# A change to a kernel

A Trainium2 kernel in Tile. Each change is traced through the code before it is run; then its result is given, and at the end why.

## The inputs

From the reference program:

~~~python
D_MODEL = 1024
BATCH = 1
SEQ = 512
DEPTH = 2
HEAD_DIM = 64
A_HEADS = 16
A_WIDTH = A_HEADS * HEAD_DIM
DILATED_PAIRS = ((128, 1), (512, 4), (2048, 16))
B_HEADS = D_MODEL // (2 * HEAD_DIM)
B_QK_WIDTH = 2 * B_HEADS * HEAD_DIM
B_V_DIM = 2 * HEAD_DIM
B_WIDTH = B_HEADS * B_V_DIM
IN_WIDTHS = (A_WIDTH, A_WIDTH, A_WIDTH, A_WIDTH,
             B_QK_WIDTH, B_QK_WIDTH, B_WIDTH, B_WIDTH,
             D_MODEL, D_MODEL)
IN_TOTAL = sum(IN_WIDTHS)
ROPE_THETA = 500000.0
ROPE_DIM = HEAD_DIM // 4
Q_BLOCK = 128
RMS_EPS = 1e-6
SUBLN_EPS = 1e-5
NEG = -1e30
kernel_name = 'hybrid_dilated_diff_gated_trunk'
_drawn_inputs = setup_inputs
def setup_inputs(seed: int = 0) -> dict:
    key = jax.random.key(seed)
    ks = jax.random.split(key, 16)
    f32 = jnp.float32
    x = jax.random.normal(ks[0], (BATCH, SEQ, D_MODEL), f32)
    norm_w = 1.0 + 0.02 * jax.random.normal(ks[1], (DEPTH, D_MODEL), f32)
    w_in = jax.random.normal(ks[2], (DEPTH, D_MODEL, IN_TOTAL), f32) * D_MODEL ** -0.5
    lambda_q1 = 0.1 * jax.random.normal(ks[3], (DEPTH, HEAD_DIM), f32)
    lambda_k1 = 0.1 * jax.random.normal(ks[4], (DEPTH, HEAD_DIM), f32)
    lambda_q2 = 0.1 * jax.random.normal(ks[5], (DEPTH, HEAD_DIM), f32)
    lambda_k2 = 0.1 * jax.random.normal(ks[6], (DEPTH, HEAD_DIM), f32)
    subln_w = 1.0 + 0.02 * jax.random.normal(ks[7], (DEPTH, B_V_DIM), f32)
    w_proj_a = jax.random.normal(ks[8], (DEPTH, A_WIDTH, D_MODEL), f32) * A_WIDTH ** -0.5
    w_proj_b = jax.random.normal(ks[9], (DEPTH, B_WIDTH, D_MODEL), f32) * B_WIDTH ** -0.5
    w_out = jax.random.normal(ks[10], (DEPTH, D_MODEL, D_MODEL), f32) * D_MODEL ** -0.5
    final_norm_w = 1.0 + 0.02 * jax.random.normal(ks[11], (D_MODEL,), f32)
    return {'x': x, 'norm_w': norm_w, 'w_in': w_in,
            'lambda_q1': lambda_q1, 'lambda_k1': lambda_k1,
            'lambda_q2': lambda_q2, 'lambda_k2': lambda_k2,
            'subln_w': subln_w, 'w_proj_a': w_proj_a, 'w_proj_b': w_proj_b,
            'w_out': w_out, 'final_norm_w': final_norm_w}
def setup_inputs(seed=0):
    import zlib
    import numpy as np
    out = dict(_drawn_inputs(seed))
    spreads = {}
    factors = {'norm_w': 3.663, 'subln_w': 8.0, 'final_norm_w': 2.828}
    for name, (base, spread) in spreads.items():
        noise = np.random.default_rng([zlib.crc32(name.encode()), seed]).standard_normal(out[name].shape)
        drawn = base * np.exp(spread * noise) if base else spread * noise
        out[name] = jnp.asarray(drawn.astype(out[name].dtype))
    for name, factor in factors.items():
        out[name] = (out[name] * factor).astype(out[name].dtype)
    return out
~~~

## The kernel

This version passes the check below. Parts that the changes do not touch are left out, as marked.

~~~python
import math
from contextlib import ExitStack
import numpy as np
import concourse.bass as bass
import concourse.tile as tile
from concourse import mybir
from concourse._compat import with_exitstack
F32 = mybir.dt.float32
F32R = mybir.dt.float32r
AF = mybir.ActivationFunctionType
OP = mybir.AluOpType
PSUM = bass.MemoryType.PSUM
DRAM = bass.MemoryType.DRAM
P = 128
T = 512
D = 1024
NB = 8
DEPTH = 2
HD = 64
SCALE = HD ** -0.5
BIG = 1e30
SWAP = [(i ^ 8) if i < 16 else i for i in range(32)]
def bits(ap):
    return ap.bitcast(F32)
@with_exitstack
def trunk_kernel(ctx: ExitStack, tc: tile.TileContext, x, xtok, ws, norm_w, subln_w, final_w, lams, negb, rope,
                 ident_in, out):
    nc = tc.nc
    fix = ctx.enter_context(tc.tile_pool(name="fix", bufs=1))
    blk = ctx.enter_context(tc.tile_pool(name="blk", bufs=32))
    wpool = ctx.enter_context(tc.tile_pool(name="wpool", bufs=3))
    att = ctx.enter_context(tc.tile_pool(name="att", bufs=2))
    tmp = ctx.enter_context(tc.tile_pool(name="tmp", bufs=10))
    small = ctx.enter_context(tc.tile_pool(name="small", bufs=4))
    psj = ctx.enter_context(tc.tile_pool(name="psj", bufs=3, space=PSUM))
    pss = ctx.enter_context(tc.tile_pool(name="pss", bufs=2, space=PSUM))
    pst = ctx.enter_context(tc.tile_pool(name="pst", bufs=2, space=PSUM))
    pso = ctx.enter_context(tc.tile_pool(name="pso", bufs=1, space=PSUM))
    dram = ctx.enter_context(tc.tile_pool(name="dram", bufs=1, space=DRAM))
    x1_dram = dram.tile([4, P, 2, T], F32, name="x1_dram")
    pa_dram = dram.tile([DEPTH, 4, P, D], F32, name="pa_dram")
    g_dram = dram.tile([DEPTH, 2, 4, P, D], F32, name="g_dram")
    v_dram = dram.tile([DEPTH, 2, 8, P, 4, P], F32, name="v_dram")
    yb_dram = dram.tile([DEPTH, 6, P, 2, T], F32, name="yb_dram")
    def b4(name):
        return blk.tile([P, 2, T], F32R, tag="b4", name=name)
    def f4(name):
        return blk.tile([P, 2, T], F32, tag="b4", name=name)
    def t2(name):
        return tmp.tile([P, T], F32, tag="t2", name=name)
    chunks, loads = plan()
    preps, need, first_prep, first_load = [], [], [], []
    n = 0
    for c, ch in enumerate(chunks):
        first_prep.append(len(preps))
        first_load.append(n)
        if ch[0] == "S":
            preps += [(c, i) for i in range(14)]
            need += [n + k for k in (3, 4, 4, 4, 5, 6, 6, 6)] + [n + 8] * 6
            n += 8
        else:
# ... lines 62 to 64 left out
            n += m
    raw, whi, wlo = {}, {}, {}
    n_load = [0]
    n_prep = [0]
    quarters = {}
    def load_to(i):
        while n_load[0] < min(i, len(loads)):
            j = n_load[0]
            if loads[j][0] == "add":
                n_load[0] += 1
                continue
            raw[j] = f4(f"raw{j}")
            to = raw[j].rearrange("p a t -> p (a t)")
            nc.sync.dma_start(to, ws[j])
            n_load[0] += 1
    def split(j, src):
        whi[j] = wpool.tile([P, 1024], F32R, tag="whi", name=f"whi{j}")
        wlo[j] = wpool.tile([P, 1024], F32R, tag="wlo", name=f"wlo{j}")
        nc.scalar.activation(whi[j], src, AF.Copy)
        nc.vector.tensor_tensor(wlo[j], src, bits(whi[j]), OP.subtract)
    def flat(t):
        return t.rearrange("p a t -> p (a t)")
    def sum_of(c, name, p, of, add):
        t = quarters[c, name, p] = f4(f"{name}_{c}{p}")
        nc.scalar.activation(flat(t), flat(of), AF.Copy, scale=-1.0)
        nc.gpsimd.dma_start(out=flat(t), in_=add, accum_op=OP.add)
    def stage_S(c, p):
        l0 = first_load[c]
        load_to(l0 + p + 1)
        quarters[c, "11", p] = raw.pop(l0 + p)
        sum_of(c, "T1", p, quarters[c, "11", p], ws[l0 + 6 + p])
    def prep_S(j, c, i):
        l0, q, p = first_load[c], quarters, i % 2
        if i < 2:
            q[c, "22", p] = raw.pop(l0 + 2 + p)
        elif i in (6, 7):
            q[c, "21", p] = raw.pop(l0 + 4 + p)
        name = ("11", "T1", "T2", "21", "T3", "22", "21")[i // 2]
        split(j, flat(q[c, name, p]))
        if i < 2:
            sum_of(c, "T3", p, q[c, "22", p], ws[l0 + 6 + p])
        elif i < 4:
            q[c, "T2", p] = f4(f"T2_{c}{p}")
            nc.vector.tensor_tensor(q[c, "T2", p], q[c, "T1", p], q[c, "22", p], OP.subtract)
        elif i in (8, 9):
            nc.vector.tensor_tensor(q[c, "21", p], q[c, "21", p], q[c, "T2", p], OP.add)
    def prep_to(i):
        while n_prep[0] <= min(i, len(preps) - 1):
            j = n_prep[0]
            c, k = preps[j]
# ... lines 115 to 117 left out
            else:
                split(j, flat(raw.pop(first_load[c] + k)))
            n_prep[0] += 1
            load_to(need[min(j + 3, len(need) - 1)])
            if j + 2 < len(preps):
                c, k = preps[j + 2]
                if chunks[c][0] == "S" and k < 2:
                    stage_S(c, k)
    chunk_no = [0]
    def next_chunk(what):
        c = chunk_no[0]
        chunk_no[0] += 1
        assert chunks[c][1] == what, (chunks[c], what)
        return c, first_prep[c]
    nw = fix.tile([P, DEPTH, NB], F32, name="nw")
    nc.sync.dma_start(nw, norm_w)
    ident = fix.tile([P, P], F32, name="ident")
    sw_in = fix.tile([P, DEPTH], F32, name="sw_in")
    nbt = fix.tile([P, 2, T], F32, name="nbt")
    ct = fix.tile([P, T], F32, name="ct")
    st = fix.tile([P, T], F32, name="st")
    rb = fix.tile([P, T], F32, name="rb")
    mhalf = fix.tile([P, 4], F32, name="mhalf")
    nc.vector.memset(mhalf, -0.5)
    pt0 = fix.tile([P, 2, 512], F32R, name="pt0")
    pt1 = fix.tile([P, 2, 640], F32R, name="pt1")
    pt2 = fix.tile([P, 2, 256], F32R, name="pt2")
    nc.gpsimd.memset(bits(pt1[:, :, 0:128]), 0.0)
    st_ = {"y": {}, "z": {}, "v": {}, "qk": {}}
    def h_block(layer, k, src):
        if k % 2 == 0 and (layer, k // 2) not in st_["hf"]:
            st_["hf"][layer, k // 2] = f4(f"hf{layer}{k // 2}")
        f = st_["hf"][layer, k // 2][:, k % 2]
        nc.scalar.activation(f, src, AF.Copy, scale=nw[:, layer, k:k + 1])
        h = b4(f"h{layer}_{k}")
        nc.vector.tensor_copy(h[:, 0], f)
        nc.vector.tensor_tensor(h[:, 1], f, bits(h[:, 0]), OP.subtract)
        st_["hnew"][k] = h
    LO, HI = slice(0, 256), slice(256, 512)
# ... lines 157 to 171 left out
    def h_split(layer, names):
        for name in names:
            for j in range(2):
                t = st_["sf"][name, j].rearrange("p k t -> p (k t)")
                s = b4(f"{name}_{layer}{j}")
                nc.scalar.activation(s[:, 0], t, AF.Copy)
                nc.vector.tensor_tensor(s[:, 1], t, bits(s[:, 0]), OP.subtract)
                st_["s"][name, j] = s
    def inv_sqrt(r, ps, scale, eps):
        nc.vector.tensor_scalar(r, ps[:, 0:4], scale, eps, OP.mult, OP.add)
        nc.gpsimd.tensor_tensor(r, r, mhalf, OP.pow)
    def square(layer, tb, c, src):
        if "ss" not in st_:
            st_["ss"] = small.tile([P, 2, 4], F32, tag="ssum", name=f"ss{layer}", bufs=2)
        ss = st_["ss"]
        scr = tmp.tile([P, T], F32, tag="t2", name=f"scr{layer}{tb}{c}")
        nc.scalar.activation(scr, src, AF.Square, accum_out=ss[:, c, tb:tb + 1])
    def rstd_cols():
        ss = st_.pop("ss")
        r = small.tile([P, 4], F32, tag="rstd", name="rstd", bufs=2)
        nc.vector.tensor_tensor(r, ss[:, 0], ss[:, 1], OP.add)
        inv_sqrt(r, r, 1.0 / D, 1e-6)
        st_["rcol"] = r
    def layer_tables():
        ps = pst.tile([P, T], F32, tag="t", name="ps_rb")
        for tb in range(4):
            nc.tensor.transpose(ps[:, tb * P:(tb + 1) * P], st_["rcol"][:, tb:tb + 1].to_broadcast([P, P]), ident)
        nc.scalar.activation(rb, ps, AF.Copy)
        nc.gpsimd.tensor_tensor(ct, rb, ct, OP.mult)
        nc.gpsimd.tensor_tensor(st, rb, st, OP.mult)
    def proj_T(what, rhs, evac, pool=None, tag="pj"):
        steps = []
        c, j0 = next_chunk(what)
        hold = {}
        def step(b, k):
            if b == 0 and k == 0:
                prep_to(j0 + 2)
            if k == 0:
                hold[b] = (pool or psj).tile([P, T], F32, tag=tag, name=f"pj{c}_{b}")
# ... lines 211 to 222 left out
        return steps
    def tok3(ps, hh, hl, wi, o, n, first, last):
        w_h, w_l = whi[wi][:, o:o + n], wlo[wi][:, o:o + n]
        nc.tensor.matmul(ps, hh, w_h, start=first, stop=False, skip_group_check=True)
        nc.tensor.matmul(ps, hh, w_l, start=False, stop=False, skip_group_check=True)
        nc.tensor.matmul(ps, hl, w_h, start=False, stop=last, skip_group_check=True)
    def proj_V(what, lhs, evac):
        steps = []
        c, j0 = next_chunk(what)
        hold = {}
        def step(tb, k):
            if tb == 0 and k == 0:
                prep_to(j0 + 2)
            if k == 0:
                hold[tb] = psj.tile([P, T], F32, tag="pj", name=f"pv{c}_{tb}")
            hb, t = lhs(k), slice(tb * P, tb * P + P)
            tok3(hold[tb][:, :256], hb[:, 0, t], hb[:, 1, t], j0 + k // 4, 256 * (k % 4), 256, k == 0, k == 7)
            if tb == 3 and k == 3:
                prep_to(j0 + 3)
            if k == 7:
                evac(tb, hold.pop(tb))
        for tb in range(4):
            for k in range(8):
                steps.append((360, lambda tb=tb, k=k: step(tb, k)))
        return steps
    ring = [0]
    def bank(name):
        ring[0] += 1
        pool, tag = (psj, "pj") if ring[0] % 5 < 3 else (pss, "s")
        return pool.tile([P, T], F32, tag=tag, name=name)
    def proj_W(what, lhs, evac):
        steps = []
        c, j0 = next_chunk(what)
        hold = {}
        def step(k, tb):
            if tb == 0 and k % 2 == 0:
                prep_to(j0 + k // 2 + 2)
            if k == 0:
                hold[tb] = bank(f"pw{c}_{tb}")
            hb, t = lhs(k), slice(tb * P, tb * P + P)
            tok3(hold[tb], hb[:, 0, t], hb[:, 1, t], j0 + k // 2, 512 * (k % 2), 512, k == 0, k == 7)
            if k == 7:
                evac(tb, hold.pop(tb))
# ... lines 266 to 269 left out
    def proj_S(what, evac, hook=None):
        steps = []
        c, j0 = next_chunk(what)
        X, Y, Z, cp = {}, {}, {}, {}
        def operand(i, kk, a):
            if i in (0, 3, 6):
                hb = st_["h"][kk + (0, 4)[i > 0]]
                o = 128 * a + (256 if i == 6 else 0)
            else:
                hb = st_["s"][{1: "S1", 2: "S2", 4: "S3", 5: "S4"}[i], kk // 2]
                o = 256 * (kk % 2) + 128 * a
            return hb[:, 0, o:o + P], hb[:, 1, o:o + P]
        def keep(name, ps, a):
            cp[name, a] = t2(f"{name}_{c}{a}")
            nc.scalar.activation(cp[name, a], ps, AF.Copy)
        def add(name, ps, a):
            t = cp.pop((name, a))
            nc.vector.tensor_tensor(t, ps, t, OP.add)
            return t
        def done(i, a):
            if i == 0:
                keep("c1", X[a], a)
            elif i == 1:
                keep("c5", Y[a], a)
            elif i == 2:
                keep("c2", X[a], a)
            elif i == 3:
                evac(a, 0, add("c1", Z.pop(a), a))
            elif i == 4:
                evac(2 + a, 1, add("c5", X[a], a))
            elif i == 5:
                evac(a, 1, add("c2", Y.pop(a), a))
            else:
                evac(2 + a, 0, X.pop(a))
        def step(i, kk, a):
            if a == 0 and kk % 2 == 0:
                prep_to(j0 + 2 * i + kk // 2 + 2)
            if kk == 0:
                if i == 0:
                    X[a] = pss.tile([P, T], F32, tag="s", name=f"X{c}_{a}")
                elif i == 1:
                    Y[a] = psj.tile([P, T], F32, tag="pj", name=f"Y{c}_{a}")
                elif i == 3:
                    Z[a] = pst.tile([P, T], F32, tag="t", name=f"Z{c}_{a}")
                if hook:
                    hook(i, a)
            ps = (X, Y, X, Z, X, Y, X)[i][a]
            hh, hl = operand(i, kk, a)
            tok3(ps, hh, hl, j0 + 2 * i + kk // 2, 512 * (kk % 2), 512, kk == 0 and i in (0, 1, 3),
                 kk == 3 and i in (3, 5, 6))
            if kk == 3:
                done(i, a)
        for i in range(7):
            for kk in range(4):
                for a in range(2):
                    steps.append((683, lambda i=i, kk=kk, a=a: step(i, kk, a)))
        return steps
    def hrhs(k):
        return st_["h"][k]
    def move(to, of):
        nc.sync.dma_start(bits(to), bits(of))
    def ev_qk(key):
        def f(b, ps):
            sw = t2(f"sw{key}{b}")
            nc.vector.stream_shuffle(sw, ps, SWAP)
            r = t2(f"rot{key}{b}")
            nc.vector.tensor_tensor(r, ps, ct, OP.mult)
            nc.gpsimd.tensor_tensor(sw, sw, st, OP.mult)
            nc.vector.tensor_tensor(r, r, sw, OP.add)
            hl = b4(f"hl{key}{b}")
            f_ = -SCALE if b == 0 else 1.0
            nc.scalar.activation(hl[:, 1], r, AF.Copy, scale=f_)
            nc.vector.scalar_tensor_tensor(hl[:, 0], r, f_, bits(hl[:, 1]), OP.mult, OP.subtract)
            if b == 0:
                qx = b4(f"qx{key}")
                for half in range(2):
                    mine = slice(64 * half, 64 * half + 64)
                    move(qx[0:64, half], hl[mine, 1])
                    move(qx[64:128, half], hl[mine, 0])
                st_["qk"][key] = [qx]
            else:
                for half in range(2):
                    kx = b4(f"kx{key}{half}")
                    mine = slice(64 * half, 64 * half + 64)
                    move(kx[0:64], hl[mine])
                    move(kx[64:128, 0], hl[mine, 1])
                    move(kx[64:128, 1], hl[mine, 0])
                    st_["qk"][key].append(kx)
        return f
    def ev_v(layer, br):
        def f(tb, half, src):
            v = t2(f"v{layer}{br}{tb}{half}") if (tb >= 2 and half == 0) else src
            nc.scalar.activation(v, src, AF.Copy, scale=st_["rcol"][:, tb:tb + 1])
            to = v_dram[layer, br, 4 * half:4 * half + 4, :, tb].rearrange("u p c -> p u c")
            nc.sync.dma_start(to, v.rearrange("p (u c) -> p u c", u=4))
        return f
    def load_v(key, store):
        store["vf"] = t2(f"vf{key}").rearrange("p (t c) -> p t c", t=4)
        nc.sync.dma_start(store["vf"], v_dram[key[0], key[1], key[2]])
    def split_v(key, store):
        n = 2 if key[1] == 0 else 1
        f = store["vf"].rearrange("p t (h d) -> p t h d", h=n)
        v = b4(f"vt{key}")
        vv = flat(v).rearrange("p (t h s d) -> p t h s d", t=4, h=n, s=2)
        nc.scalar.activation(vv[:, :, :, 0], f, AF.Copy)
        nc.vector.tensor_tensor(vv[:, :, :, 1], f, bits(vv[:, :, :, 0]), OP.subtract)
        store["v"] = flat(v).rearrange("p (t c) -> p t c", t=4)
    def ev_gate(layer, which):
        def f(tb, half, src):
            g = t2(f"g{layer}{which}{tb}{half}") if (tb >= 2 and half == 0) else src
            nc.scalar.activation(g, src, AF.Sigmoid, scale=st_["rcol"][:, tb:tb + 1])
            nc.sync.dma_start(g_dram[layer, which, tb, :, T * half:T * half + T], g)
        return f
    def ev_z(key):
        def f(b, ps):
            if b == 0:
                st_["z"][key] = att.tile([P, 2, T], F32, tag="z", name=f"z{key}")
            z = st_["z"][key]
            nc.vector.tensor_tensor(z[:, b], ps, rb, OP.mult)
            if b == 1:
                nc.scalar.activation(z, z, AF.Silu)
        return f
    def s_steps(key, half, br, store):
        qx, kx = st_["qk"][key][0], st_["qk"][key][1 + half]
        mn = small.tile([P, 4], F32, tag="mn", name=f"mn{key}{half}")
        den = small.tile([P, 4], F32, tag="den", name=f"den{key}{half}")
        pr = store["p", half] = []
        store["den", half] = den
        def s(i):
            n = (i + 1) * P
            ps = pss.tile([P, T], F32, tag="s", name=f"s{key}{half}{i}")
            q = qx[:, half, i * P:(i + 1) * P]
            if i == 1:
                p = att.tile([P, n], F32, tag="p1", bufs=3, name=f"p{key}{half}1")
            else:
                if i == 0:
                    store["pt", half] = f4(f"p{key}{half}").rearrange("p a t -> p (a t)")
                c = (896, 0, 512, 0)[i]
                p = store["pt", half][:, c:c + n]
            bias = nbt[:, br, 384 - 128 * i:512]
            if i == 0:
                nc.tensor.matmul(ps[:, :2 * P], q, kx[:, :, :P], start=True, stop=True)
                nc.vector.tensor_tensor(p, ps[:, :P], bias, OP.add)
                bias = p
                ps = ps[:, P:]
            else:
                nc.tensor.matmul(ps[:, :n], q, kx[:, 0, :n], start=True, stop=False)
                nc.tensor.matmul(ps[:, :n], q, kx[:, 1, :n], start=False, stop=True)
            nc.vector.tensor_tensor_reduce(p, ps[:, :n], bias, 1.0, 3e38, OP.add, OP.min, mn[:, i:i + 1])
            nc.scalar.activation(p, p, AF.Exp, bias=mn[:, i:i + 1], scale=-1.0, accum_out=den[:, i:i + 1])
            pr.append(p)
        return [(520, lambda i=i: s(i)) for i in range(4)]
    def t_steps(key, pr):
        def t(which):
            ps = pst.tile([P, T], F32, tag="t", name=f"t{key}{which}")
            if which == 0:
                todo = [(0, i, i * P) for i in range(4)]
                n, dst = 512, pt0[:, :, 0:512]
            elif which == 1:
                todo = [(3, 3, 0)] + [(1, i, i * P) for i in range(1, 4)]
                n, dst = 512, pt1[:, :, 128:640]
            else:
                todo = [(2, 2, 0), (2, 3, P)]
                n, dst = 256, pt2[:, :, 0:256]
            for j, i, c in todo:
                nc.tensor.transpose(ps[:, c:c + P], pr[i][:, j * P:(j + 1) * P], ident)
            nc.scalar.activation(dst[:, 0], ps[:, :n], AF.Copy)
            nc.vector.tensor_tensor(dst[:, 1], ps[:, :n], bits(dst[:, 0]), OP.subtract)
        return [(440, lambda w=w: t(w)) for w in range(3)]
    def pt_rhs(j, s):
        return [pt0[:, s, 0:512], pt1[:, s, 256:640], pt2[:, s, 0:256], pt1[:, s, 0:256]][j]
    def pt_block(j, i, s):
        t, c = ((pt0, i * P), (pt1, 256 + (i - 1) * P), (pt2, (i - 2) * P), (pt1, P))[j]
        return t[:, s, c:c + P]
    COL = [0, 128, 256, 256]
    def a_pair(layer, u):
        key = (layer, 0, u)
        store = {}
        def norm(half):
            r = small.tile([P, 4], F32, tag="r", name=f"r{key}{half}")
            nc.vector.reciprocal(r, store["den", half])
            for i in range(4):
                p = store["p", half][i]
                nc.scalar.activation(p, p, AF.Copy, scale=r[:, i:i + 1])
        def pv(half):
            o = pso.tile([P, T], F32, tag="o", name=f"o{key}{half}")
            for n, j in enumerate((0, 1, 3, 2)):
                v = store["v"][:, j, P * half:P * half + P]
                for s in range(2):
                    nc.tensor.matmul(o[:, COL[j]:], v, pt_rhs(j, s), start=(n == 0 and s == 0), stop=(n == 3 and s == 1))
            if half == 0:
                store["y"] = t2(f"y{key}")
                mine, other = slice(0, 64), slice(64, 128)
            else:
                mine, other = slice(64, 128), slice(0, 64)
            c = t2(f"c{key}{half}")
            nc.scalar.activation(c[mine], o[other], AF.Copy)
            nc.vector.tensor_tensor(store["y"][mine], o[mine], c[mine], OP.add)
        def fin():
            y = b4(f"ya{key}")
            st_["y"][layer, 0, u] = y
            f = store["y"]
            nc.vector.tensor_tensor(f, f, st_["z"][layer, 0, u // 2][:, u % 2], OP.mult)
            nc.scalar.activation(y[:, 0], f, AF.Copy)
            nc.vector.tensor_tensor(y[:, 1], f, bits(y[:, 0]), OP.subtract)
        def scores(half):
            ss = s_steps(key, half, 0, store)
            if half == 0:
                load_v(key, store)
            else:
                ss = [(0, lambda: split_v(key, store))] + ss
            w, f = ss[-1]
            ss[-1] = (w, lambda: (f(), norm(half)))
            return ss
        def values(half):
            vv = t_steps((key, half), store["p", half]) + [(1200, lambda: pv(half))]
            return vv + [(0, fin)] if half else vv
        return scores, values
    def b_head(layer, u):
        key = (layer, 1, u)
        store = {}
        def comb():
            r = small.tile([P, 4], F32, tag="rb0", name=f"rb{key}")
            q = small.tile([P, 4], F32, tag="rb1", name=f"rq{key}")
            nc.vector.reciprocal(q, store["den", 1])
            nc.vector.reciprocal(r, store["den", 0])
            nc.vector.scalar_tensor_tensor(q, q, nlam[:, layer:layer + 1], store["den", 0], OP.mult, OP.mult)
            store["r"] = r
            for i in range(4):
                p, p2 = store["p", 0][i], store["p", 1][i]
                nc.vector.scalar_tensor_tensor(p, p2, q[:, i:i + 1], p, OP.mult, OP.add)
        def pv(half):
            ps = pso.tile([P, T], F32, tag="o", name=f"o{key}{half}")
            for n in range(2):
                i = 2 * half + n
                for j in range(i + 1):
                    v = store["v"][:, j]
                    for s in range(2):
                        nc.tensor.matmul(ps[:, 256 * n:256 * n + 256], pt_block(j, i, s), v,
                                         start=(j == 0 and s == 0), stop=(j == i and s == 1))
            if half == 0:
                store["o"] = tmp.tile([P, 4, P], F32, tag="t2", name=f"of{key}")
                store["ss"] = small.tile([P, 4], F32, tag="rs", name=f"rs{key}")
            o = store["o"][:, 2 * half:2 * half + 2]
            pp = ps.rearrange("p (n s d) -> p n s d", n=2, s=2)
            nc.scalar.activation(o, pp[:, :, 0], AF.Copy)
            nc.vector.tensor_tensor(o, pp[:, :, 1], o, OP.add)
            for n in range(2):
                i = 2 * half + n
                r = store["r"][:, i:i + 1]
                scr = small.tile([P, P], F32, tag="sqs", name=f"sqs{key}{i}", bufs=2)
                nc.scalar.activation(scr, o[:, n], AF.Square, scale=r, accum_out=store["ss"][:, i:i + 1])
        def rms():
            r = store["ss"]
            inv_sqrt(r, r, 1.0 / P, 1e-5)
        def scale():
            r = store["ss"]
            nc.vector.tensor_tensor(r, r, store["r"], OP.mult)
            o = store["o"]
            nc.vector.tensor_tensor(o, o, r.unsqueeze(2).to_broadcast([P, 4, P]), OP.mult)
        def turn():
            ps = pst.tile([P, T], F32, tag="t", name=f"ot{key}")
            for tb in range(4):
                nc.tensor.transpose(ps[:, tb * P:(tb + 1) * P], store["o"][:, tb], ident)
            f = t2(f"yf{key}")
            z = st_["z"][layer, 1, u // 2][:, u % 2]
            nc.vector.scalar_tensor_tensor(f, ps, subw[:, layer:layer + 1], z, OP.mult, OP.mult)
            y = b4(f"yb{key}")
            st_["y"][layer, 1, u] = y
            nc.scalar.activation(y[:, 0], f, AF.Copy)
            nc.vector.tensor_tensor(y[:, 1], f, bits(y[:, 0]), OP.subtract)
            if u < 6:
                nc.sync.dma_start(yb_dram[layer, u], bits(y))
        def scores(half):
            ss = s_steps(key, half, 1, store)
            if half == 0:
                load_v(key, store)
            else:
                ss = [(0, lambda: split_v(key, store))] + ss
                w, f = ss[-1]
                ss[-1] = (w, lambda: (f(), comb()))
            return ss
        def values(half):
            if half == 0:
                return t_steps((key, 0), store["p", 0]) + [(900, lambda: pv(0)), (900, lambda: pv(1))]
            return [(0, rms), (0, scale), (0, lambda: None), (430, turn)]
        return scores, values
    def back(layer):
        for u in range(6):
            y = st_["y"][layer, 1, u] = b4(f"yr{layer}{u}")
            nc.sync.dma_start(bits(y), yb_dram[layer, u])
    def run(main, side=()):
        tot_m = sum(w for w, _ in main) or 1
        done, j = 0.0, 0
        n = len(side)
        for w, f in main:
            f()
            done += w
            while j < n and (j + 1) / (n + 1) <= done / tot_m:
                side[j][1]()
                j += 1
        while j < n:
            side[j][1]()
            j += 1
    def qk(layer, br, u):
        return lambda: proj_T((layer, "qk", br, u), hrhs, ev_qk((layer, br, u)))
    def zz(layer, br, s):
        return lambda: proj_T((layer, "z", br, s), hrhs, ev_z((layer, br, s)))
    def vs(layer, br):
        return lambda: proj_S((layer, "v", br), ev_v(layer, br))
    def gate(layer, which):
        return lambda: proj_S((layer, "gate", which), ev_gate(layer, which))
    pres = {}
    def pa(layer, i):
        c = slice(256 * i, 256 * i + 256)
        def pre():
            st_["pg", i] = f4(f"pg{layer}{i}").rearrange("p a (b c) -> p (a b) c", b=2)
            nc.sync.dma_start(st_["pg", i], g_dram[layer, 0, :, :, c].rearrange("t p c -> p t c"))
        def ev(tb, ps):
            t = st_["pg", i]
            nc.vector.tensor_tensor(t[:, tb], ps[:, :256], t[:, tb], OP.mult)
            if tb == 3:
                nc.sync.dma_start(pa_dram[layer, :, :, c].rearrange("t p c -> p t c"), t)
        pres[i] = pre
        return lambda: proj_V((layer, "pa", i), lambda k: st_["y"][layer, 0, k], ev)
    def turned(name, of):
        ps = pst.tile([P, T], F32, tag="t", name=name)
        for tb in range(4):
            nc.tensor.transpose(ps[:, tb * P:(tb + 1) * P], of(tb), ident)
        return ps
    def pb(layer, i):
        c = slice(T * i, T * i + T)
        m = {}
        def pre():
            for tb in range(4):
                m[tb] = f4(f"m{layer}{i}{tb}")
                nc.sync.dma_start(m[tb][:, 0], g_dram[layer, 1, tb, :, c])
                nc.sync.dma_start(m[tb][:, 1], pa_dram[layer, tb, :, c])
        def ev(tb, ps):
            g = m[tb]
            nc.vector.tensor_tensor(g[:, 0], ps, g[:, 0], OP.mult)
            nc.vector.tensor_tensor(g[:, 0], g[:, 0], g[:, 1], OP.add)
        def turn(j):
            k = 4 * i + j
            ps = turned(f"mt{layer}{k}", lambda tb: m[tb][:, 0, j * P:(j + 1) * P])
            mm = b4(f"mg{layer}{k}")
            st_["mg", k] = mm
            nc.scalar.activation(mm[:, 0], ps, AF.Copy)
            nc.vector.tensor_tensor(mm[:, 1], ps, bits(mm[:, 0]), OP.subtract)
        def turns():
            return [(300, lambda j=j: turn(j)) for j in range(4)]
        main = lambda: [(0, pre)] + proj_W((layer, "pb", i), lambda k: st_["y"][layer, 1, k], ev)
        return main, turns
    def outp(layer, i):
        c = slice(T * i, T * i + T)
        r = {}
        def pre():
            for tb in range(4):
                r[tb] = t2(f"xr{layer}{i}{tb}")
                nc.sync.dma_start(r[tb], xtok[tb, :, i])
        def ev(tb, ps):
            nc.vector.tensor_tensor(r[tb], ps, r[tb], OP.add)
            nc.sync.dma_start(x1_dram[tb, :, i], r[tb])
            square(layer + 1, tb, i, r[tb])
        def turn(j):
            h_block(layer + 1, 4 * i + j, turned(f"xt{layer}{i}{j}", lambda tb: r[tb][:, j * P:(j + 1) * P]))
        def turns():
            return [(300, lambda j=j: turn(j)) for j in range(4)]
        main = lambda: [(0, pre)] + proj_W((layer, "out", i), lambda k: st_["mg", k], ev)
        return main, turns
    xo = {}
    def final_out(layer, i):
        def pre():
            for tb in range(4):
                if i == 0:
                    xo[tb] = f4(f"xo{tb}")
                nc.sync.dma_start(xo[tb][:, i], x1_dram[tb, :, i])
        def ev(tb, ps):
            r = xo[tb][:, i]
            nc.vector.tensor_tensor(r, ps, r, OP.add)
            square(DEPTH, tb, i, r)
            if i == 1:
                ss = st_["ss"]
                rs = small.tile([P, 2], F32, tag="rf", name=f"rf{tb}")
                nc.vector.tensor_tensor(rs[:, 0:1], ss[:, 0, tb:tb + 1], ss[:, 1, tb:tb + 1], OP.add)
                nc.vector.tensor_scalar(rs[:, 0:1], rs[:, 0:1], 1.0 / D, 1e-6, OP.mult, OP.add)
                nc.gpsimd.tensor_tensor(rs[:, 1:2], rs[:, 0:1], mhalf[:, 0:1], OP.pow)
            nc.vector.tensor_tensor(r, r, fwb[:, i], OP.mult)
            if i == 1:
                nc.scalar.activation(xo[tb][:, 0], xo[tb][:, 0], AF.Copy, scale=rs[:, 1:2])
                nc.sync.dma_start(out[tb, :, 0], xo[tb][:, 0])
                nc.vector.tensor_scalar(xo[tb][:, 1], xo[tb][:, 1], rs[:, 1:2], None, OP.mult)
                nc.sync.dma_start(out[tb, :, 1], xo[tb][:, 1])
        return lambda: [(0, pre)] + proj_W((layer, "out", i), lambda k: st_["mg", k], ev)
    def chain(*parts):
        s = []
        for p in parts:
            s += p()
        return s
    st_["hnew"], st_["hf"], st_["sf"], st_["s"] = {}, {}, {}, {}
    for i in range(4):
        xt = f4(f"x0_{i}")
        st_["hf"][0, i] = xt
        if i == 0:
            for k in range(2):
                nc.sync.dma_start(xt[:, k], x[k])
                load_to(k + 1)
        else:
            nc.sync.dma_start(xt, x[2 * i:2 * i + 2].rearrange("m p t -> p m t"))
    xts = []
    for tb in range(4):
# ... lines 681 to 688 left out
    for tb in range(4):
# ... lines 690 to 693 left out
    nc.sync.dma_start(st, rope[1])
    nc.sync.dma_start(nbt, negb)
    nc.sync.dma_start(sw_in, subln_w)
    nlam = fix.tile([P, DEPTH], F32, name="nlam")
    subw = fix.tile([P, DEPTH], F32, name="subw")
    def lambdas():
        lam_t = t2("lam_t")
        nc.sync.dma_start(lam_t, bass.AP(tensor=lams.tensor, offset=lams.offset, ap=[[0, P], [1, DEPTH * 4 * HD]]))
        lam_in = lam_t.rearrange("p (l i d) -> p l i d", l=DEPTH, i=4)
        e = small.tile([P, DEPTH, 2], F32, tag="lam", name="lam_e", bufs=1)
        scr = small.tile([P, HD], F32, tag="lams", name="lam_s", bufs=1)
        for layer in range(DEPTH):
# ... lines 706 to 709 left out
        for layer in range(DEPTH):
            init = 0.8 - 0.6 * math.exp(-0.3 * layer)
            nc.vector.tensor_tensor(nlam[:, layer:layer + 1], e[:, layer, 1:2], e[:, layer, 0:1], OP.subtract)
            nc.vector.tensor_scalar(nlam[:, layer:layer + 1], nlam[:, layer:layer + 1], -init, None, OP.add)
            nc.vector.tensor_scalar(subw[:, layer:layer + 1], sw_in[:, layer:layer + 1], 1.0 - init, None, OP.mult)
    for layer in range(DEPTH):
        st_["h"] = dict(st_["hnew"])
        st_["hnew"] = {}
        heads = [a_pair(layer, u) for u in range(8)] + [b_head(layer, u) for u in range(8)]
        late = []
        t = []
        for i, pool, tag in ((0, pss, "s"), (1, psj, "pj")):
            t += proj_T((layer, "z", 0, i), hrhs, lambda b, ps, e=ev_z((layer, 0, i)): late.append((e, b, ps)), pool, tag)
        def tables():
            rstd_cols()
            layer_tables()
            for e, b, ps in late:
                e(b, ps)
            late.clear()
        run(t[:25] + [(0, lambda: h_sums(layer, ("S1", "S2"))), (0, lambda: h_split(layer, ("S1", "S2"))), (0, tables)] + t[25:])
        for e, b, ps in late:
            e(b, ps)
        if layer == 0:
            lambdas()
        g = gate(layer, 0)()
        run(g[:4] + [(0, lambda: h_sums(layer, ("S3", "S4")))] + g[4:12] + [(0, lambda: h_split(layer, ("S3", "S4")))] + g[12:])
        run(vs(layer, 0)())
        run(gate(layer, 1)())
        run(qk(layer, 0, 0)())
        run(vs(layer, 1)())
        todo = {"qk": qk, "z": zz, "pa": pa}
        for w, names in enumerate(WINDOWS):
            side = []
            for half in range(2):
                here = heads[w][0](half)
                side += mix(here, heads[w - 1][1](half)) if w else here
            main = chain(*[todo[n[0]](layer, *n[1:]) for n in names])
            main = [(0, pres[n[1]]) for n in names if n[0] == "pa"] + main
            run(main + [(0, lambda: back(layer))] if w == 15 else main, side)
        last = layer + 1 == DEPTH
        b = [pb(layer, i) for i in range(2)]
        rest = heads[15][1](0) + heads[15][1](1) + [(0, lambda: None)] * 2
        if last:
            fwb = f4("fwb")
            nc.sync.dma_start(fwb, bass.AP(tensor=final_w.tensor, offset=final_w.offset, ap=[[0, P], [1, D]]))
            run(b[0][0](), rest)
            run(b[1][0](), b[0][1]())
            run(final_out(layer, 0)(), b[1][1]())
            run(final_out(layer, 1)())
        else:
            o = [outp(layer, i) for i in range(2)]
            run(b[0][0](), rest)
            run(b[1][0](), b[0][1]())
            run(b[1][1]())
            run(o[0][0]())
            nc.sync.dma_start(ct, rope[0])
            nc.sync.dma_start(st, rope[1])
            run(o[1][0](), o[0][1]())
            run(o[1][1]())
def mix(a, b):
    n, m = len(a), len(b)
    steps = [((i + 0.5) / n, 0, a[i]) for i in range(n)] + [((i + 0.6) / m, 1, b[i]) for i in range(m)]
    return [s[2] for s in sorted(steps, key=lambda s: s[:2])]
def windows():
    w = [[] for _ in range(16)]
    for u in range(1, 16):
        w[u - 1].append(("qk", u // 8, u % 8))
    for s, at in ((2, 3), (3, 5), (4, 7), (5, 11), (6, 13), (7, 15)):
        w[at].insert(0, ("z", s // 4, s % 4))
    for i, at in enumerate((9, 10, 12, 14)):
        w[at].append(("pa", i))
    return w
WINDOWS = windows()
def plan():
    chunks, loads = [], []
    r = np.arange
    for layer in range(DEPTH):
        order = [("z", 0, 0), ("z", 0, 1), ("gate", 0), ("v", 0), ("gate", 1), ("qk", 0, 0), ("v", 1)] + [n for w in WINDOWS for n in w]
        order += [(n, i) for n in ("pb", "out") for i in range(2)]
        for n in order:
            kind = {"gate": "S", "v": "S", "qk": "T", "z": "T", "pa": "V", "pb": "W", "out": "W"}[n[0]]
            chunks.append((kind, (layer, *n)))
            mat = n[0] if n[0] in ("pa", "pb", "out") else "in"
            if kind == "S":
                c = 8192 + 1024 * n[1] if n[0] == "gate" else 2048 + 4096 * n[1]
                f = [r(c, c + 512), r(c + 512, c + 1024)]
                for kh, p, fh in ((0, 0, 0), (0, 1, 0), (1, 0, 1), (1, 1, 1), (1, 0, 0), (1, 1, 0), (0, 0, 1), (0, 1, 1)):
                    loads.append((kind if kh >= fh else "add", mat, layer, 512 * kh + 256 * p, 256, f[fh]))
            elif kind == "W":
                for p in range(4):
                    loads.append((kind, mat, layer, 256 * p, 256, r(512 * n[1], 512 * n[1] + 512)))
            else:
                if n[0] == "qk":
                    q = 4096 * n[1] + 128 * n[2]
                    c = np.concatenate([r(q, q + 128), r(q + 1024, q + 1152)])
# ... lines 805 to 807 left out
                for p in range(2):
                    loads.append((kind, mat, layer, 512 * p, 512, c))
    return chunks, loads
def stream(mats):
    loads = plan()[1]
    o = np.empty((len(loads), P, 1024), np.float32)
    for i, (_, mat, layer, r0, n, c) in enumerate(loads):
        w = mats[mat][layer, r0:r0 + n, c[0]:c[0] + len(c)] if c[-1] - c[0] == len(c) - 1 else mats[mat][layer, r0:r0 + n][:, c]
        o[i].reshape(P, n // P, len(c))[:] = w.reshape(n // P, P, len(c)).transpose(1, 0, 2)
    return o
def tables():
    f = np.float32
    a = np.arange(0, 16, 2, dtype=f) / f(16)
    inv = f(1.0) / np.power(500000.0, a.astype(np.float64)).astype(f)
    ang = np.arange(T, dtype=f)[:, None] * inv[None, :].astype(f)
    c, s = np.cos(ang.astype(np.float64)).astype(f), np.sin(ang.astype(np.float64)).astype(f)
    rope = np.zeros((2, P, T), f)
    rope[0] = 1.0
    for h in (0, 64):
        for half in range(2):
# ... lines 828 to 838 left out
def kernel(x, norm_w, w_in, lambda_q1, lambda_k1, lambda_q2, lambda_k2, subln_w, w_proj_a, w_proj_b, w_out,
# ... lines 840 to 856 left out
    args = [nc.dram_tensor(f"{n}_d", a.shape, mybir.dt.from_np(a.dtype), kind="ExternalInput").ap()
            for n, a in arrays.items()]
    o = nc.dram_tensor("out_d", (4, P, 2, T), F32, kind="ExternalOutput").ap()
# ... lines 860 to 865 left out
~~~

## The check

Each version is built for the chip and then run in the instruction-level simulator with its race detector on. The run must end, and the outputs must be finite and agree with the reference within bounds. A version can fail by a data race, a semaphore race, a deadlock, NaN or inf, wrong values, a read of memory that it has not written, or a refusal by the build. The simulator fills memory that was never written with NaN and refuses most reads of bytes that still belong to an earlier tile. Tile gives a tile its slot at its first write; tiles of one tag take their slots in the order in which the code first writes them, while other ready work may be reordered; a deadlock over slots is found when the kernel is built.

## Change 1, to the kernel above

~~~diff
--- before.py
+++ after.py
@@ -19,6 +19,7 @@
 HD = 64
 SCALE = HD ** -0.5
 BIG = 1e30
+LAG = 6000
 SWAP = [(i ^ 8) if i < 16 else i for i in range(32)]
 def bits(ap):
     return ap.bitcast(F32)
@@ -27,7 +28,7 @@
                  ident_in, out):
     nc = tc.nc
     fix = ctx.enter_context(tc.tile_pool(name="fix", bufs=1))
-    blk = ctx.enter_context(tc.tile_pool(name="blk", bufs=32))
+    blk = ctx.enter_context(tc.tile_pool(name="blk", bufs=29))
     wpool = ctx.enter_context(tc.tile_pool(name="wpool", bufs=3))
     att = ctx.enter_context(tc.tile_pool(name="att", bufs=2))
     tmp = ctx.enter_context(tc.tile_pool(name="tmp", bufs=10))
@@ -73,8 +74,11 @@
             if loads[j][0] == "add":
                 n_load[0] += 1
                 continue
-            raw[j] = f4(f"raw{j}")
-            to = raw[j].rearrange("p a t -> p (a t)")
+            if loads[j][0] == "S":
+                t = f4(f"raw{j}")
+            else:
+                t = wpool.tile([P, 2, T], F32, tag="raw", name=f"raw{j}")
+            raw[j], to = t, flat(t)
             nc.sync.dma_start(to, ws[j])
             n_load[0] += 1
     def split(j, src):
@@ -327,7 +331,7 @@
     def hrhs(k):
         return st_["h"][k]
     def move(to, of):
-        nc.sync.dma_start(bits(to), bits(of))
+        nc.gpsimd.dma_start(bits(to), bits(of))
     def ev_qk(key):
         def f(b, ps):
             sw = t2(f"sw{key}{b}")
@@ -361,7 +365,7 @@
             v = t2(f"v{layer}{br}{tb}{half}") if (tb >= 2 and half == 0) else src
             nc.scalar.activation(v, src, AF.Copy, scale=st_["rcol"][:, tb:tb + 1])
             to = v_dram[layer, br, 4 * half:4 * half + 4, :, tb].rearrange("u p c -> p u c")
-            nc.sync.dma_start(to, v.rearrange("p (u c) -> p u c", u=4))
+            nc.scalar.dma_start(to, v.rearrange("p (u c) -> p u c", u=4))
         return f
     def load_v(key, store):
         store["vf"] = t2(f"vf{key}").rearrange("p (t c) -> p t c", t=4)
@@ -378,7 +382,7 @@
         def f(tb, half, src):
             g = t2(f"g{layer}{which}{tb}{half}") if (tb >= 2 and half == 0) else src
             nc.scalar.activation(g, src, AF.Sigmoid, scale=st_["rcol"][:, tb:tb + 1])
-            nc.sync.dma_start(g_dram[layer, which, tb, :, T * half:T * half + T], g)
+            nc.scalar.dma_start(g_dram[layer, which, tb, :, T * half:T * half + T], g)
         return f
     def ev_z(key):
         def f(b, ps):
@@ -390,12 +394,13 @@
                 nc.scalar.activation(z, z, AF.Silu)
         return f
     def s_steps(key, half, br, store):
-        qx, kx = st_["qk"][key][0], st_["qk"][key][1 + half]
-        mn = small.tile([P, 4], F32, tag="mn", name=f"mn{key}{half}")
-        den = small.tile([P, 4], F32, tag="den", name=f"den{key}{half}")
-        pr = store["p", half] = []
-        store["den", half] = den
         def s(i):
+            if i == 0:
+                store["mn", half] = small.tile([P, 4], F32, tag="mn", name=f"mn{key}{half}")
+                store["den", half] = small.tile([P, 4], F32, tag="den", name=f"den{key}{half}")
+                store["p", half] = []
+            qx, kx = st_["qk"][key][0], st_["qk"][key][1 + half]
+            mn, den, pr = store["mn", half], store["den", half], store["p", half]
             n = (i + 1) * P
             ps = pss.tile([P, T], F32, tag="s", name=f"s{key}{half}{i}")
             q = qx[:, half, i * P:(i + 1) * P]
@@ -419,8 +424,9 @@
             nc.scalar.activation(p, p, AF.Exp, bias=mn[:, i:i + 1], scale=-1.0, accum_out=den[:, i:i + 1])
             pr.append(p)
         return [(520, lambda i=i: s(i)) for i in range(4)]
-    def t_steps(key, pr):
+    def t_steps(key, store, half):
         def t(which):
+            pr = store["p", half]
             ps = pst.tile([P, T], F32, tag="t", name=f"t{key}{which}")
             if which == 0:
                 todo = [(0, i, i * P) for i in range(4)]
@@ -475,14 +481,14 @@
         def scores(half):
             ss = s_steps(key, half, 0, store)
             if half == 0:
-                load_v(key, store)
+                ss = [(0, lambda: load_v(key, store))] + ss
             else:
                 ss = [(0, lambda: split_v(key, store))] + ss
             w, f = ss[-1]
             ss[-1] = (w, lambda: (f(), norm(half)))
             return ss
         def values(half):
-            vv = t_steps((key, half), store["p", half]) + [(1200, lambda: pv(half))]
+            vv = t_steps((key, half), store, half) + [(1200, lambda: pv(half))]
             return vv + [(0, fin)] if half else vv
         return scores, values
     def b_head(layer, u):
@@ -539,11 +545,11 @@
             nc.scalar.activation(y[:, 0], f, AF.Copy)
             nc.vector.tensor_tensor(y[:, 1], f, bits(y[:, 0]), OP.subtract)
             if u < 6:
-                nc.sync.dma_start(yb_dram[layer, u], bits(y))
+                nc.gpsimd.dma_start(yb_dram[layer, u], bits(y))
         def scores(half):
             ss = s_steps(key, half, 1, store)
             if half == 0:
-                load_v(key, store)
+                ss = [(0, lambda: load_v(key, store))] + ss
             else:
                 ss = [(0, lambda: split_v(key, store))] + ss
                 w, f = ss[-1]
@@ -551,13 +557,23 @@
             return ss
         def values(half):
             if half == 0:
-                return t_steps((key, 0), store["p", 0]) + [(900, lambda: pv(0)), (900, lambda: pv(1))]
+                return t_steps((key, 0), store, 0) + [(900, lambda: pv(0)), (900, lambda: pv(1))]
             return [(0, rms), (0, scale), (0, lambda: None), (430, turn)]
         return scores, values
     def back(layer):
         for u in range(6):
             y = st_["y"][layer, 1, u] = b4(f"yr{layer}{u}")
             nc.sync.dma_start(bits(y), yb_dram[layer, u])
+    def merge(main, side):
+        done, j = 0.0, 0
+        for w, f in main:
+            f()
+            done += w
+            while j < len(side) and side[j][0] <= done:
+                side[j][1]()
+                j += 1
+        for _, f in side[j:]:
+            f()
     def run(main, side=()):
         tot_m = sum(w for w, _ in main) or 1
         done, j = 0.0, 0
@@ -579,18 +595,19 @@
         return lambda: proj_S((layer, "v", br), ev_v(layer, br))
     def gate(layer, which):
         return lambda: proj_S((layer, "gate", which), ev_gate(layer, which))
-    pres = {}
+    def pres_of(layer, i):
+        def pre():
+            c = slice(256 * i, 256 * i + 256)
+            st_["pg", i] = f4(f"pg{layer}{i}").rearrange("p a (b c) -> p (a b) c", b=2)
+            nc.sync.dma_start(st_["pg", i], g_dram[layer, 0, :, :, c].rearrange("t p c -> p t c"))
+        return pre
     def pa(layer, i):
         c = slice(256 * i, 256 * i + 256)
-        def pre():
-            st_["pg", i] = f4(f"pg{layer}{i}").rearrange("p a (b c) -> p (a b) c", b=2)
-            nc.sync.dma_start(st_["pg", i], g_dram[layer, 0, :, :, c].rearrange("t p c -> p t c"))
         def ev(tb, ps):
             t = st_["pg", i]
             nc.vector.tensor_tensor(t[:, tb], ps[:, :256], t[:, tb], OP.mult)
             if tb == 3:
-                nc.sync.dma_start(pa_dram[layer, :, :, c].rearrange("t p c -> p t c"), t)
-        pres[i] = pre
+                nc.gpsimd.dma_start(pa_dram[layer, :, :, c].rearrange("t p c -> p t c"), t)
         return lambda: proj_V((layer, "pa", i), lambda k: st_["y"][layer, 0, k], ev)
     def turned(name, of):
         ps = pst.tile([P, T], F32, tag="t", name=name)
@@ -629,7 +646,7 @@
                 nc.sync.dma_start(r[tb], xtok[tb, :, i])
         def ev(tb, ps):
             nc.vector.tensor_tensor(r[tb], ps, r[tb], OP.add)
-            nc.sync.dma_start(x1_dram[tb, :, i], r[tb])
+            nc.gpsimd.dma_start(x1_dram[tb, :, i], r[tb])
             square(layer + 1, tb, i, r[tb])
         def turn(j):
             h_block(layer + 1, 4 * i + j, turned(f"xt{layer}{i}{j}", lambda tb: r[tb][:, j * P:(j + 1) * P]))
@@ -738,27 +755,34 @@
         run(qk(layer, 0, 0)())
         run(vs(layer, 1)())
         todo = {"qk": qk, "z": zz, "pa": pa}
-        for w, names in enumerate(WINDOWS):
-            side = []
-            for half in range(2):
-                here = heads[w][0](half)
-                side += mix(here, heads[w - 1][1](half)) if w else here
-            main = chain(*[todo[n[0]](layer, *n[1:]) for n in names])
-            main = [(0, pres[n[1]]) for n in names if n[0] == "pa"] + main
-            run(main + [(0, lambda: back(layer))] if w == 15 else main, side)
+        main, side = [], []
+        for w in range(17):
+            names = WINDOWS[w] if w < 16 else []
+            here = [heads[w][0](half) if w < 16 else [] for half in range(2)]
+            there = [heads[w - 1][1](half) if w else [] for half in range(2)]
+            steps = mix(here[0], there[0]) + mix(here[1], there[1])
+            new = [(0, pres_of(layer, n[1])) for n in names if n[0] == "pa"]
+            new += chain(*[todo[n[0]](layer, *n[1:]) for n in names])
+            if w == 15:
+                new.append((0, lambda: back(layer)))
+            if w == 16:
+                b = [pb(layer, i) for i in range(2)]
+                new = b[0][0]()
+            first, length = sum(m[0] for m in main), sum(m[0] for m in new)
+            end = first + length * (0.7 if w == 16 else 1) + LAG * (w < 15)
+            first += LAG * (w < 16)
+            side += [(first + (end - first) * (j + 1) / (len(steps) + 1), f) for j, (_, f) in enumerate(steps)]
+            main += new
+        merge(main, side)
         last = layer + 1 == DEPTH
-        b = [pb(layer, i) for i in range(2)]
-        rest = heads[15][1](0) + heads[15][1](1) + [(0, lambda: None)] * 2
         if last:
             fwb = f4("fwb")
             nc.sync.dma_start(fwb, bass.AP(tensor=final_w.tensor, offset=final_w.offset, ap=[[0, P], [1, D]]))
-            run(b[0][0](), rest)
             run(b[1][0](), b[0][1]())
             run(final_out(layer, 0)(), b[1][1]())
             run(final_out(layer, 1)())
         else:
             o = [outp(layer, i) for i in range(2)]
-            run(b[0][0](), rest)
             run(b[1][0](), b[0][1]())
             run(b[1][1]())
             run(o[0][0]())
@@ -775,7 +799,7 @@
     for u in range(1, 16):
         w[u - 1].append(("qk", u // 8, u % 8))
     for s, at in ((2, 3), (3, 5), (4, 7), (5, 11), (6, 13), (7, 15)):
-        w[at].insert(0, ("z", s // 4, s % 4))
+        w[at].append(("z", s // 4, s % 4))
     for i, at in enumerate((9, 10, 12, 14)):
         w[at].append(("pa", i))
     return w
~~~

### Trace

1. Hunks, in order.
- `LAG = 6000`, a new schedule constant.
- `blk` goes from 32 to 29 buffers (tag "b4", 4096 bytes each).
- `load_to` puts raw weights that are not kind "S" in `wpool`, tag "raw", 3 buffers.
- `move`, the `yb_dram`, `pa_dram` and `x1_dram` stores go from sync to gpsimd. The `v_dram` and `g_dram` stores go from sync to scalar.
- `s_steps` and `t_steps` look up `st_["qk"]`, `mn`, `den` and `store["p", half]` when a step runs.
- `load_v` becomes a step of weight 0.
- `pres` becomes `pres_of`; `merge` is new.
- The window loop becomes one list with a lagged side, with window 16 holding `pb` 0. `fwb` is loaded after it.
- `z` is appended after `qk` in `windows()`.

2. SBUF space. Three b4 slots fewer give back 3 × 4096 = 12288 bytes per partition. Tag "raw" is [P, 2, 512] F32, 4096 bytes, times `bufs=3` = 12288. The sum is unchanged. No PSUM pool changes.

3. New names. `flat` is defined after `load_to` in the function, but the first printed call of `load_to` is in the `x0_` loop, long after. `raw.pop` still finds the same keys, and `split(j, flat(raw.pop(...)))` accepts the same shape. "add" loads still return before any tile. `pres_of(layer, n[1])` fills `st_["pg", i]` before the `pa` step that reads it, because `new` starts with it.

4. Chunk order. `next_chunk` asserts the order of construction against `plan()`. Both walk `WINDOWS`, so the moved `z` moves in both. `b[0][0]()` is built at w = 16, after all sixteen chains; `b[1][0]()` comes later, and `plan` lists pb 0, pb 1, out 0, out 1. The assertion holds.

5. Are scores run before their `qk`? Parts of `proj_T` are left out; `t[:25]` splits two such chunks and fits 16 steps each. The nearest printed weight, for three 512-column products, is 683, so a chunk is about 10928. Head w is projected in window w − 1; side w starts at `first + LAG`. Head 0 is projected before the loop. At w = 0 the side starts at 6000, at w = 8 at its window's start plus 6000. Every `st_["qk"][key]` exists, `kx` halves included, since they come from the last step of a finished chunk.

6. The moved `z` is the riskiest lookup: can `turn` read `st_["z"]` before it is made, or after the product with `rb` but before the `Silu`? z(1,1) is in window 11 after qk 12, so the window is about 21856 long. Head 10's `turn` is in side 11. Half 0 has 5 + 5 steps and half 1 has 5 + 4, 19 in all, with `turn` last. Its target is 6000 + 21856 × 19/20 = 26763, beyond the end of z at 21856. Window 13 is the same for head 12.
 Window 15 has no lag at its end: z(1,3) alone, 10928. `turn` of head 14 is due at 6000 + 4928 × 0.95 = 10681. After the fifteenth of 16 steps `done` is 10245, so it follows the sixteenth, whose evacuation at b = 1 does `AF.Silu` over all of z. The lookup is safe, though by less than one step.
 For A heads, z(0,2) comes in window 3 and `fin` of head 4 in side 5; z(0,3) in window 5 and head 6 in side 7.

7. Slots of tag "z", two. z(0,2) takes the slot of z(0,0), last read by head 1's `fin` in side 2. z(1,1) in window 11 takes z(0,3)'s, last read in side 8. z(1,3) takes z(1,1)'s, last read in side 12, whose end is 6000 into window 13. Each release lies earlier in the code than the write.

8. `pa` needs all ya tiles. `pa` 0 is in window 9 behind qk 10, so it starts at 10928. Head 7's `fin` is in side 8, which ends 6000 into window 9. `st_["y"][layer, 0, 7]` exists.

9. Window 16. The side runs over 0.7 of `pb` 0. `values(0)` and `values(1)` of head 15 give 5 + 4 steps, the last at 0.63 of the length. `proj_W` takes k as its outer loop, so k = 7 starts at 0.875; `st_["y"][layer, 1, 7]` is there. k = 0 to 5 come from `back`, at the end of window 15; k = 6 from head 14. `mix([], b)` never divides by n = 0. Scores are all emitted by the end of window 15, so `bank` does not hold "s" slots against them.

10. Can 29 b4 slots deadlock in the windows? First writes go in code order, so what counts is tiles whose release needs a later b4 tile. Around window 9 to 14, at the `kx` writes of head w + 1: h 8, ya 8, pg at most 1, head w's qx and kx 3, head w + 1's qx, kx and hl 4, head w's first score tile 1. That is 25. Head w − 1's score tiles and `vt` are released by `t_steps` and `pv`, which write only "t", "o", t2 and the fixed `pt0` to `pt2`, hence need no later b4 tile. The raw tiles, formerly in this count, are gone. 25 fits 29.

11. The S phases. At gate 0 after four steps: h 8, S1 and S2 split 4, hf 4, and of the quarters 22 ×2, 21 ×2, T3 ×2, T2 ×1, T1 ×1 = 8. Total 24. `h_sums` is left out; its four sums, a number taken from `h_split`'s loop over two names and two j, are not in this count. The next write, T2_1, is the 25th, and hf is released by sums already emitted. In the v 1 chunk: h 8, s 8, head 0's qx and kx 3, quarters at most 9 = 28. Tight, but without a cycle in the printed lines.

12. The end of a layer. During pb 1: y 8, m 4 + 4, mg 4, `fwb` 1 = 21. In `final_out` 0: mg 8, m 4, `fwb`, xo 4 = 17. Both are well under 29.

13. Tag "raw", three slots. `load_to(need[min(j + 3, ...)])` runs after split j, so about three raws are outstanding; the `need` lines for T, V and W are left out. More outstanding loads would only wait, since a split needs whi, wlo and its own raw, never a later raw.

14. Changed queues. `move` copies F32 bits to F32 bits, with no cast and no transpose; sync, scalar and gpsimd may all issue plain SBUF and DRAM copies. The Trainium skill says that DMAs are not ordered by sharing an engine or queue and that only the completion semaphore orders them. The old sync queue therefore gave no order that is lost here: `v_dram`, `g_dram`, `yb_dram`, `pa_dram` and `x1_dram` are pool tiles whose writes and reads are tracked, and the read of each is emitted after its writes. hl and qx are tracked likewise.

15. t2 and small tags. `load_v` holds `vf` from the start of scores(0) to `split_v`, shorter than before. With one `vf`, one y or of, `sw`, r and c, live t2 tiles stay under 10. `mn` and `den` are created one step before their first write, in the same order.

16. Weighing. No fault was met. The riskiest access is head 14's `turn` on z(1,3), closed by its target 10681 against `done` of 10245 before the last z step. The remaining doubt is the b4 count of 28 in the S phases, part of which rests on unseen lines. The forecast is that the version should pass; a slot deadlock is the next likeliest end.

Verdict before the run: it passes the check (chance of passing: 80 in 100).

### Result

The version passed the check. It also gave the right result on a Trainium2 chip.

## Why change 1 passed

A near version deadlocked:

~~~text
DeadlockException: Deadlock detected!
Tile s(0, 1, 6)12_5866 (needed by I-5867, InstMatmult from kernel.py::421) is waiting for a slot of tag 's' of pool 'pss' (bufs=2); all of that tag's slots are held by pw32_2_5858, pw32_3_5862.
Tile pw33_1_6228 (needed by I-6229, InstMatmult from kernel.py::230) is waiting for a slot of tag 'pj' of pool 'psj' (bufs=3); all of that tag's slots are held by pw32_0_5844, pw32_1_5854, pw33_0_6224.
Tile whi118_6218 (needed by I-6220, InstActivation from kernel.py::87) is waiting for a slot of tag 'whi' of pool 'wpool' (bufs=3); all of that tag's slots are held by whi115_5908, whi116_6124, whi117_6158.
[cut]
~~~

From that version to this one:

~~~diff
--- before.py
+++ after.py
@@ -769,6 +769,8 @@
                 b = [pb(layer, i) for i in range(2)]
                 new = b[0][0]()
-            start, length = sum(m[0] for m in main), sum(m[0] for m in new) * (0.7 if w == 16 else 1)
-            side += [(start + LAG * (w < 16 or 0.5) + length * (j + 1) / (len(steps) + 1), f) for j, (_, f) in enumerate(steps)]
+            first, length = sum(m[0] for m in main), sum(m[0] for m in new)
+            end = first + length * (0.7 if w == 16 else 1) + LAG * (w < 15)
+            first += LAG * (w < 16)
+            side += [(first + (end - first) * (j + 1) / (len(steps) + 1), f) for j, (_, f) in enumerate(steps)]
             main += new
         merge(main, side)
@@ -797,7 +799,7 @@
     for u in range(1, 16):
         w[u - 1].append(("qk", u // 8, u % 8))
-    for s, at in ((2, 3), (3, 5), (4, 7), (5, 11), (6, 13), (7, 14)):
+    for s, at in ((2, 3), (3, 5), (4, 7), (5, 11), (6, 13), (7, 15)):
         w[at].append(("z", s // 4, s % 4))
-    for i, at in enumerate((9, 10, 11, 12)):
+    for i, at in enumerate((9, 10, 12, 14)):
         w[at].append(("pa", i))
     return w
~~~

The place most easily broken is the end of the lag: head 15's scores take "s" slots of `pss` (`bufs=2`), and `bank` takes the same tag for `pb` 0. Here `end = first + length * (0.7 if w == 16 else 1) + LAG * (w < 15)` ends side 15 with window 15, and `first += LAG * (w < 16)` starts side 16 without a lag. So every `s(i)` of head 15 is emitted before the first `bank` call.

In the near version each target was `start + LAG * (w < 16 or 0.5) + length * ...`, so side 15 ran up to 6000 into window 16. Its message fits: `s(0, 1, 6)12`, by its name half 1, step 2 of the last B head but one in zero-based count, key u = 6, waits for "s" while `pw32_2` and `pw32_3` hold both slots. That key is head 14, whose scores belong to side 14; in the near version window 15 had no entry `z` (it stood at 14), so window 15's main had only `back`, of weight 0. Head 14's lagged scores therefore fell after window 15 and into `pb` 0. Moving `("z", 1, 3)` to window 15 gives that lag 10928 of main work, and `LAG * (w < 15)` stops side 15 at its end. The banks of `pb` 0 are freed only by `evac` at k = 7, after k = 6 has read `st_["y"][layer, 1, 6]`, which head 14's `turn` writes after those scores; that closes the cycle.

The trace in hindsight. The forecast was right. Step 9 decided it, with "Scores are all emitted by the end of window 15, so `bank` does not hold "s" slots against them"; step 6 supplies window 15's length. Recounted at the trace's 683 per step, 6000 + 4928 × 19/20 = 10681.6 against 15 × 683 = 10245 holds, and step 9's 0.7 × 9/10 = 0.63 holds.

At least two clauses are false, without effect on the verdict. Step 15 says that `mn` and `den` are created one step before their first write, but `s(0)` both creates and first writes them. Step 10's list of what `t_steps` and `pv` write leaves out the `small` tags "rs" and "sqs" of the B head's `pv`; neither is a b4 tile, so its conclusion stands. Steps 5 and 6 rest on a guessed `proj_T` weight and step count, step 11 on `h_sums` being left out and on a quarter count, step 13 on the left-out `need` lines. The result settles the doubt over b4 slots in step 16: the build found no deadlock with 29.

To carry over. When side work is delayed behind main work and both draw on one PSUM tag, check that the last delayed first write of that tag is emitted before the main work takes slots it releases only after that side work; check that each window carries enough main weight to absorb the delay.
